# A change to a kernel

A Trainium2 kernel in raw Bass. Each change is traced through the code before it is run; then its result is given, and at the end why.

## The inputs

From the reference program:

~~~python
D_MODEL = 1024
BATCH = 1
SEQ = 256
DEPTH = 2
N_A_LAYERS = DEPTH // 2
N_B_LAYERS = DEPTH - N_A_LAYERS
S5_GROUP = 16
S5_GROUPS = D_MODEL // S5_GROUP
S5_STATE = 64
N_HEADS = 16
HEAD_DIM = D_MODEL // N_HEADS
MOBA_BLOCK = 256
MOBA_TOPK = 3
Q_CHUNK = 32
D_FF = 256 * ((8 * D_MODEL // 3 + 255) // 256)
EPS = 1e-6
NEG = -1e30
kernel_name = 'hybrid_s5_moba_macaron_yoco'
_drawn_inputs = setup_inputs
def setup_inputs(seed: int = 0) -> dict:
    key = jax.random.key(seed)
    ks = jax.random.split(key, 22)
    f32 = jnp.float32
    n_a, n_b = N_A_LAYERS, N_B_LAYERS
    G, P, GC = S5_GROUPS, S5_STATE, S5_GROUP
    def nrm(k, shape, scale):
        return jax.random.normal(k, shape, f32) * scale
    def gain(k, shape):
        return 1.0 + 0.02 * jax.random.normal(k, shape, f32)
    n_idx = jnp.arange(P, dtype=f32)
    return {
        'x': jax.random.normal(ks[0], (BATCH, SEQ, D_MODEL), f32),
        'ffn1_norm': gain(ks[1], (DEPTH, D_MODEL)),
        'ffn1_w_in': nrm(ks[2], (DEPTH, D_MODEL, 2 * D_FF), D_MODEL ** -0.5),
        'ffn1_w_out': nrm(ks[3], (DEPTH, D_FF, D_MODEL), D_FF ** -0.5),
        'mix_norm': gain(ks[4], (DEPTH, D_MODEL)),
        'ffn2_norm': gain(ks[5], (DEPTH, D_MODEL)),
        'ffn2_w_in': nrm(ks[6], (DEPTH, D_MODEL, 2 * D_FF), D_MODEL ** -0.5),
        'ffn2_w_out': nrm(ks[7], (DEPTH, D_FF, D_MODEL), D_FF ** -0.5),
        's5_a_re': -0.5 + 0.01 * jax.random.normal(ks[8], (n_a, G, P), f32),
        's5_a_im': math.pi * n_idx + 0.01 * jax.random.normal(ks[9], (n_a, G, P), f32),
        's5_b_re': nrm(ks[10], (n_a, G, P, GC), (2 * GC) ** -0.5),
        's5_b_im': nrm(ks[11], (n_a, G, P, GC), (2 * GC) ** -0.5),
        's5_c_re': nrm(ks[12], (n_a, G, GC, P), P ** -0.5),
        's5_c_im': nrm(ks[13], (n_a, G, GC, P), P ** -0.5),
        's5_d': nrm(ks[14], (n_a, D_MODEL), 1.0),
        's5_log_step': jax.random.uniform(ks[15], (n_a, G), f32, math.log(1e-3), math.log(1e-1)),
        's5_w_glu': nrm(ks[16], (n_a, D_MODEL, 2 * D_MODEL), D_MODEL ** -0.5),
        'kv_norm': gain(ks[17], (D_MODEL,)),
        'w_kv': nrm(ks[18], (D_MODEL, 2 * D_MODEL), D_MODEL ** -0.5),
        'w_q': nrm(ks[19], (n_b, D_MODEL, D_MODEL), D_MODEL ** -0.5),
        'w_o': nrm(ks[20], (n_b, D_MODEL, D_MODEL), D_MODEL ** -0.5),
        'final_norm': gain(ks[21], (D_MODEL,)),
    }
def setup_inputs(seed=0):
    import zlib
    import numpy as np
    out = dict(_drawn_inputs(seed))
    spreads = {}
    factors = {'ffn1_norm': 4.609,
     'mix_norm': 5.778,
     'ffn2_norm': 5.108,
     's5_a_re': 8.0,
     's5_b_re': 2.77,
     's5_b_im': 2.745,
     's5_c_re': 2.786,
     's5_c_im': 2.774,
     'kv_norm': 7.363,
     'final_norm': 2.751}
    for name, (base, spread) in spreads.items():
        noise = np.random.default_rng([zlib.crc32(name.encode()), seed]).standard_normal(out[name].shape)
        drawn = base * np.exp(spread * noise) if base else spread * noise
        out[name] = __import__('jax').numpy.asarray(drawn.astype(out[name].dtype))
    for name, factor in factors.items():
        out[name] = (out[name] * factor).astype(out[name].dtype)
    return out
~~~

## The kernel

This version passes the check below. Parts that the changes do not touch are left out, as marked.

~~~python
import math
from contextlib import ExitStack
import concourse.bass as bass
from concourse import mybir
ALU = mybir.AluOpType
ACT = mybir.ActivationFunctionType
F32 = mybir.dt.float32
F32R = mybir.dt.float32r
AX_X = mybir.AxisListType.X
P = 128
HP = P // 2
TOK = 256
TT = TOK // P
# ... lines 14 to 16 left out
FT = FF // P
HEADS = 16
HD = D // HEADS
PAIRS = HEADS // 2
SW = P + TOK
# ... lines 22 to 25 left out
STEP = 4
CH = TOK // STEP
NB = 512
HB = NB // 2
KU = 2
UW = KU * NB
RAW = 6
WS = 4
LEAD = 3
WARM = 13
SMALLS = 25
W2_SLOTS = 3
Z_SLOTS = 6
NEG = -1e30
ROUND = 1.5 * 2.0 ** 23
TWO_PI = (6.28125, 0.0019350051879882812, 2.0 * math.pi - 6.28125 - 0.0019350051879882812)
PI_LOW = 3.1415925
PHASES = [
    ("in", 11, DT, 0), ("out", 2, FT, None), ("glu", 4, DT, 0),
    ("in", 11, DT, 1), ("out", 2, FT, None),
    ("k", 2, DT, 0), ("v", 2, DT, 0), ("in", 11, DT, 1), ("out", 2, FT, None),
    ("q", 2, DT, 0), ("o", 2, DT, 1), ("in", 11, DT, 0), ("out", 2, FT, None),
]
# ... lines 49 to 54 stand in the diff
        self.n, self.name, self.blocks, self.kt, self.xbuf = n, name, blocks, kt, xbuf
        self.upb = kt // KU
        self.units = blocks * self.upb
def plan():
    out, unit, block, drained, acts, hid, sq, xt, xs, kq = [], 0, 0, 0, 0, 0, 0, 0, 0, 0
    for n, (name, blocks, kt, xbuf) in enumerate(PHASES):
        p = Phase(n, name, blocks, kt, xbuf)
        p.unit0, p.block0, p.hid0 = unit, block, hid
        p.drained0, p.kq0 = drained, kq
        p.acts0 = acts
        unit, block = unit + p.units, block + blocks
        if name in ("k", "q"):
            kq += TT * blocks
        else:
            drained += TT * blocks
        acts += TT * blocks if name in ("in", "glu") else 0
        hid += blocks if name == "in" else 0
        out.append(p)
    return out
def follow_ups(p, phases, b, j, chained=True):
    if p.n == 0 and b == 1:
        return [(p, 0, j - 2)] if j >= 2 else []
    if p.n == 0 and b == 2:
        return ([(p, 0, j + 2)] if j < 2 else []) + [(p, 1, j)]
# ... lines 79 to 84 stand in the diff
    blocks = [(p, b) for p in phases for b in range(p.blocks)]
    ctx = ExitStack()
    def sb(name, shape, dt=F32, where=None):
        return (where or ctx).enter_context(nc.sbuf_tensor(name, shape, dt))
    def sem(name):
        return ctx.enter_context(nc.semaphore(name))
    with ctx:
        raw = sb("raw", [P, RAW, UW])
        w_hi = sb("w_hi", [P, WS, UW], F32R)
        w_lo = sb("w_lo", [P, WS, UW], F32R)
        x0_hi = sb("x0_hi", [P, DT, TOK], F32R)
        x0_lo = sb("x0_lo", [P, DT, TOK], F32R)
        h = sb("h", [P, TT, D])
        prod = sb("prod", [P, 2, TT, HB])
        act_out = sb("act_out", [P, TT, HB])
        ident = sb("ident", [P, P])
        gains_skip = sb("gains_skip", [P, 8 * DT])
# ... lines 102 to 112 left out
        with ExitStack() as area:
            xt = sb("xt", [P, DT, TOK], F32, area)
        with ExitStack() as area:
# ... lines 116 to 121 left out
            u = sb("u", [P, DT, TOK], F32, area)
# ... lines 123 to 132 left out
        hid_hi = sb("hid_hi", [P, FT, TOK], F32R)
        hid_lo = sb("hid_lo", [P, FT, TOK], F32R)
# ... lines 135 to 140 left out
            c_early = sb("c_early", [P, 2, 2, PPT, STEP + 1, 32], F32, area)
            decay_even = sb("decay_even", [P, PPT, 2, CH], F32, area)
            skip_eye = sb("skip_eye", [P, DT, 32], F32, area)
            with ExitStack() as inner:
                tmp = sb("tmp", [P, 4, GP * S5_J], F32, inner)
            with ExitStack() as inner:
                c_late = sb("c_late", [P, 2, PPT, STEP + 1, 32], F32, inner)
                decay_odd = sb("decay_odd", [P, PPT, 2, CH], F32, inner)
        x1_hi = sb("x1_hi", [P, DT, TOK], F32R)
        x1_lo = sb("x1_lo", [P, DT, TOK], F32R)
        k_sb = sb("k_sb", [P, DT, TOK])
        v_sb = sb("v_sb", [P, TT, HEADS, HD + 1])
        q_sb = sb("q_sb", [P, DT, TOK])
        kq = sb("kq", [P, TT, NB])
        o_tok = sb("o_tok", [P, 2, TT, P])
        mn = sb("mn", [P, HEADS, TT])
        rsum = sb("rsum", [P, 2, 2 * TT])
# ... lines 158 to 163 stand in the diff
        LATE = (1, FINAL)
        SPLIT_IN_S5 = ((2, 0, 0), (2, 0, 1))
        def c_bd(d):
            return c_late if d % 3 == 2 else c_early[:, d % 3]
        def decay(d):
            return decay_odd if d % 2 else decay_even
        def w_blocks(d, cols):
# ... lines 171 to 176 stand in the diff
        def prep_bank(d):
            return 2 * d if d < 2 else TA
        def k_bank(d):
            return TB if d == 1 else TA
        def left(p, b):
            return WS if p.n in LATE and b == p.blocks - 1 else 0
        def bank(gb, tok):
            return 2 * ((gb + 1) % 2) + tok
        def halved(a):
            return a.rearrange("p (c x) -> p c x", c=2)
        landed = [sem(f"landed{i}") for i in range(RAW)]
        hi_done = sem("hi_done")
        lo_done = sem("lo_done")
        unit_used = sem("unit_used")
        tok0_done = sem("tok0_done")
        drained = sem("drained")
        kq_drained = sem("kq_drained")
        act_ready = sem("act_ready")
        hid_turned = sem("hid_turned")
        hid_hi_done = sem("hid_hi_done")
        hid_ready = sem("hid_ready")
# ... lines 198 to 281 left out
        def _(sp):
            def load(gu):
# ... lines 284 to 287 left out
                if gu == 0:
                    for i in range(KU):
                        cols = slice(NB * i, NB * i + NB)
# ... lines 291 to 310 left out
            for q in range(TT):
                for ready, cols in ((left_ready, slice(0, NB)), (right_ready, slice(NB, D))):
# ... lines 313 to 316 left out
        def _(pool):
            pool.memset(ident[:, :], 0.0).then_inc(pool_step, 1)
            pool.memset(mhalf[:, :], -0.5).then_inc(consts, 1)
            pool.wait_ge(pool_step, 1)
            pool.affine_select(out=ident[:, :], in_=ident[:, :], compare_op=ALU.not_equal, fill=1.0,
# ... lines 322 to 331 left out
            pool.tensor_tensor(eye[:, :], ident[:, 0:32], ident[:, 32:64], ALU.add)\
                .then_inc(pool_step, 1)
            for n in range(2, PPT):
                pool.wait_ge(pool_step, 3 + n)
                pool.tensor_tensor(eye[:, :], eye[:, :], ident[:, 32 * n:32 * n + 32], ALU.add)\
# ... lines 337 to 359 left out
            def cmul(o_r, o_i, a_r, a_i, b_r, b_i, t1, t2):
                tt(t1, a_r, b_r, ALU.mult)
                tt(t2, a_i, b_i, ALU.mult)
                tt(o_r, t1, t2, ALU.subtract)
# ... lines 364 to 406 left out
            made["half"], made["turn"] = steps[0], cur
# ... lines 408 to 421 left out
            tt(s(T1), s(T1), s(T2), ALU.subtract)
# ... lines 423 to 429 left out
            last = STEP - 1
            tt(t(2), w2[:, 0, 1], wide(FR), ALU.mult)
            tt(t(3), w2[:, 1, 1], wide(FI), ALU.mult)
            tt(w2[:, 0, last], t(2), t(3), ALU.subtract)
            tt(t(2), w2[:, 0, 1], wide(NFI), ALU.mult)
            tt(t(3), w2[:, 1, 1], wide(FR), ALU.mult)
            tt(w2[:, 1, last], t(2), t(3), ALU.subtract)
# ... lines 437 to 443 left out
            def mask_w(d):
                for g in range(2):
                    cols = slice(S5_J * g, S5_J * g + S5_J)
# ... lines 447 to 462 left out
            pool.wait_ge(unit_used, phases[1].unit0 + phases[1].units - WS)
# ... lines 464 to 476 left out
            pool.wait_ge(unit_used, phases[8].unit0 + phases[8].units)
            for q0, c0, w in ((0, 0, P), (P, P, TOK)):
# ... lines 479 to 481 left out
            for q0, c0, w in ((0, 0, P), (P, P, TOK)):
# ... lines 483 to 495 left out
        def _(act):
            act.dma_start(gains_skip[:, :], io["gains_skip"]).then_inc(par_in, 16)
            act.wait_ge(consts, 1)
            act.activation(act_out[:, 0, 0:TT], mhalf[:, :], ACT.Copy).then_inc(warm, 1)
            act.dma_start(sm[:, 0:3, :].rearrange("p n g -> p (n g)"), io["a_step"]).then_inc(s5_a_in, 16)
            tally = {"sq": 2 * TT}
            def split(gu):
# ... lines 503 to 507 left out
                act.activation(w_hi[:, gu % WS, :], raw[:, gu % RAW, :], ACT.Copy)\
                   .then_inc(hi_done, 1)
            def block_done(p, b, q):
                if q == 0:
                    act.wait_ge(tok0_done, p.block0 + b + 1)
                else:
                    act.wait_ge(unit_used, p.unit0 + (b + 1) * p.upb)
            def gate(p, b):
                for q in range(TT):
                    block_done(p, b, q)
                    if b == 0 and q == 0 and p.name == "in":
                        act.wait_ge(rs_ready, NORM[p.n])
                    if p.block0 + b > 0:
                        act.wait_ge(drained, p.drained0 + TT * (b - 1) + q + 1)
                    act.wait_ge(sq_done, tally["sq"])
                    if p.name == "in":
                        act.activation(act_out[:, q, :], ps[:, bank(p.block0 + b, q), 0:HB],
                                       ACT.Silu, scale=rs[:, q:q + 1]).then_inc(act_ready, 1)
                    else:
# ... lines 527 to 536 stand in the diff
                    act.wait_ge(sq_done, tally["sq"])
                    tally["sq"] += 1
                    act.activation(act_out[:, q, :] if w == HB else
                                   act_out[:, :, :].rearrange("p q x -> p (q x)"),
                                   h[:, q, w * b:w * b + w], ACT.Square,
                                   accum_out=ss[:, q, b:b + 1]).then_inc(sq_done, 1)
            def high_x(n, c):
                act.wait_ge(h_turned, turned[n, c] + 1)
                for gain, buf in X_OF[n]:
                    for i in range(2):
                        d = 2 * c + i
                        act.activation(x_hi[buf][:, d, :],
                                       ps[:, TA + turned[n, c] % 2, i * TOK:i * TOK + TOK],
                                       ACT.Copy, scale=gains[:, gain, d:d + 1]).then_inc(x_hi_done, 1)
            def drain_kq(p, b):
                if b == 0:
                    act.wait_ge(rs_ready, NORM[p.n])
                for q in range(TT):
                    block_done(p, b, q)
                    if p.kq0 or b:
                        act.wait_ge(kq_turned, p.kq0 + TT * b)
                    act.activation(kq[:, q, :], ps[:, bank(p.block0 + b, q), :], ACT.Copy,
                                   scale=rs[:, q:q + 1]).then_inc(kq_drained, 1)
# ... lines 560 to 567 stand in the diff
                if p.name in ("out", "o") and j == 0:
                    squares(p, b, NB)
                if p.n in (4, 8, 10) and j == 1:
                    for c in (2 * b, 2 * b + 1):
                        high_x(p.n, c)
                if p.name in ("k", "q") and j == 0:
                    drain_kq(p, b)
            def dense(n, chained=True):
                p = phases[n]
                for b in range(p.blocks):
# ... lines 578 to 583 stand in the diff
                            input_squares()
                        if n == 0 and b == 1 and j == 1:
                            s5_angles()
                        if n == 1 and b == 1 and 3 <= j < 3 + len(early_masks):
                            early_masks[j - 3]()
            def input_squares():
                act.wait_ge(warm, 1)
                for q in range(TT):
                    act.wait_ge(h_in[q], 16)
                    for c in range(2):
                        if q or c:
                            act.wait_ge(sq_done, 2 * q + c)
                        act.activation(act_out[:, :, :].rearrange("p q x -> p (q x)"),
                                       h[:, q, NB * c:NB * c + NB], ACT.Square,
                                       accum_out=ss[:, q, c:c + 1]).then_inc(sq_done, 1)
            def half_c(d, g):
                if d == 0 and g == 0:
# ... lines 601 to 603 left out
                cols = slice(S5_J * g, S5_J * g + S5_J)
                act.activation(c_bd(d)[:, :, :, :, cols].rearrange("p r g t j -> p r (g t) j"),
                               cp[:, :, PPT * d:PPT * d + PPT, :, :]
                               .rearrange("p r g t j -> p r (g t) j"),
                               ACT.Copy, scale=half[:, g:g + 1]).then_inc(c_ready, 1)
# ... lines 609 to 614 left out
            def split_first(i):
                cols = slice(NB * i, NB * i + NB)
                act.wait_ge(first_in[i], 16)
                act.activation(w_hi[:, 0, cols], raw[:, 0, cols], ACT.Copy)\
                   .then_inc(hi_done if i == KU - 1 else high_first, 1)
            act.wait_ge(par_in, 16)
            for d in range(DT):
                if d % 2 == 0:
                    act.wait_ge(x_in[d // 2], 16)
                act.activation(x_hi[0][:, d, :], xt[:, d, :], ACT.Copy, scale=gains[:, 0, d:d + 1])\
# ... lines 625 to 635 left out
            for i in range(LEAD):
                split(phases[2].unit0 + i)
            def input_tile(d):
                act.wait_ge(hn_turned, d // 2 + 1)
                act.activation(u[:, d, :].rearrange("p (s c) -> p s c", c=CH),
                               ps[:, HN_BANK[d // 2], d % 2 * TOK:d % 2 * TOK + TOK]
                               .rearrange("p (c s) -> p s c", s=STEP),
                               ACT.Copy, scale=gains[:, 1, d:d + 1]).then_inc(u_ready, 1)
            def prep_copy(d):
# ... lines 645 to 647 left out
                for g in range(2):
                    cols = slice(HP * g, HP * g + HP)
                    act.activation(w2_t[:, d % W2_SLOTS, :, :, cols].rearrange("p r s x -> p (r s) x"),
                                   ps[:, prep_bank(d) + g, :].rearrange("p (a x) -> p a x", x=HP),
                                   ACT.Copy).then_inc(prep_copied, 1)
            def k_copy(d):
                act.wait_ge(k_done, d + 1)
                act.activation(k_t[:, d, :, :].rearrange("p s x -> p (s x)"), ps[:, k_bank(d), 0:P],
                               ACT.Copy).then_inc(k_copied, 1)
            def mask_w(d):
                act.wait_ge(prep_done, d - 1)
                act.wait_ge(k_done, d - 1)
                for g in range(2):
                    cols = slice(S5_J * g, S5_J * g + S5_J)
                    act.activation(w_blocks(d, cols), w_columns(d), ACT.Copy, scale=half[:, g:g + 1])\
# ... lines 663 to 667 left out
            def gelu(d):
# ... lines 669 to 671 left out
                act.activation(z_place(d).rearrange("p (c s) -> p c s", s=STEP),
                               ps[:, 4 + d % 2, 0:TOK].rearrange("p (s c) -> p c s", c=CH),
                               ACT.Gelu_apprx_tanh).then_inc(z_ready, 1)
                act.wait_ge(z_ready, d + 1)
                act.activation(x_hi[0][:, d, :], z_place(d), ACT.Copy).then_inc(x_hi_done, 1)
# ... lines 677 to 694 left out
            for n, b, j in SPLIT_IN_S5:
                split(phases[n].unit0 + j + LEAD)
# ... lines 697 to 702 left out
            def exps(i):
                if i >= 2:
                    act.wait_ge(t_done, i - 1)
                for g in range(2):
                    for q, a, w in ((0, 0, P), (1, P, TOK)):
# ... lines 708 to 710 left out
            def pt_copy(i):
# ... lines 712 to 714 left out
                for g in range(2):
                    act.activation(pt[:, i % 2, g, :], ps[:, 2 + g, 0:SW], ACT.Copy)\
                       .then_inc(pt_ready, 1)
            def high_o(i):
                act.wait_ge(o_turned, i + 1)
                act.activation(x_hi[1][:, i, :], ps[:, 5, 0:TOK], ACT.Copy).then_inc(x_hi_done, 1)
            exps(0)
            drain_kq(phases[9], 1)
# ... lines 723 to 733 left out
            for q in range(TT):
                act.wait_ge(end_scaled, q + 1)
                act.wait_ge(end_rs, q + 1)
                act.activation(fin[:, q, 0:NB], fin[:, q, 0:NB], ACT.Copy, scale=rs[:, q:q + 1])\
                   .then_inc(left_ready, 1)
        @block.vector
        def _(dve):
# ... lines 741 to 745 left out
            def split(gu):
# ... lines 747 to 749 left out
                dve.tensor_tensor(w_lo[:, gu % WS, :], raw[:, gu % RAW, :],
                                  w_hi[:, gu % WS, :].bitcast(F32), ALU.subtract)\
# ... lines 752 to 757 left out
            def low_x(src, dst, d, gain=None):
                tally["x"] += 1
                dve.wait_ge(x_hi_done, tally["x"])
                if gain is None:
                    ins = dve.tensor_tensor(dst[1][:, d, :], src, dst[0][:, d, :].bitcast(F32),
                                            ALU.subtract)
                else:
                    ins = dve.scalar_tensor_tensor(dst[1][:, d, :], src, gains[:, gain, d:d + 1],
                                                   dst[0][:, d, :].bitcast(F32),
                                                   ALU.mult, ALU.subtract)
                ins.then_inc(x_ready, 1)
            def low_turned(n, c):
                dve.wait_ge(x_hi_done, tally["x"] + 2 * len(X_OF[n]))
                for gain, buf in X_OF[n]:
                    for i in range(2):
                        low_x(ps[:, TA + turned[n, c] % 2, i * TOK:i * TOK + TOK],
                              (x_hi[buf], x_lo[buf]), 2 * c + i, gain)
            def gated(p, b):
                for q in range(TT):
# ... lines 777 to 786 stand in the diff
                        cols = slice(HB * b, HB * b + HB)
                        link(dve.tensor_tensor(prod[:, 0, q, :], ps[:, bank(gb, q), 0:HB],
                                               act_out[:, q, :], ALU.mult))
# ... lines 790 to 801 stand in the diff
                    cols = slice(NB * b, NB * b + NB)
                    dve.scalar_tensor_tensor(h[:, q, cols], ps[:, bank(p.block0 + b, q), :],
                                             0.5 if p.name == "out" else 1.0, h[:, q, cols],
                                             ALU.mult, ALU.add).then_inc(drained, 1)
            def values(p, b):
                if b == 0:
                    dve.wait_ge(rs_ready, NORM[p.n])
                for q in range(TT):
                    block_done(p, b, q)
                    dve.tensor_scalar(v_sb[:, q, HEADS // 2 * b:HEADS // 2 * (b + 1), 0:HD],
                                      ps[:, bank(p.block0 + b, q), :]
                                      .rearrange("p (n x) -> p n x", x=HD),
                                      rs[:, q:q + 1], None, ALU.mult).then_inc(drained, 1)
            def turned_kq(p, b):
                for c in range(2):
                    t = p.kq0 + 2 * b + c
                    d = 4 * b + 2 * c
                    dve.wait_ge(kq_turned, t + 1)
                    dst = (k_sb if p.name == "k" else q_sb)[:, d:d + 2, :]
                    dve.tensor_scalar(dst.rearrange("p f x -> p (f x)"), ps[:, KT + c, :],
                                      1.0 if p.name == "k" else HD ** -0.5, None, ALU.mult)\
                       .then_inc(kq_ready, 1)
# ... lines 824 to 831 stand in the diff
                    residual(p, b)
                if p.n in (4, 8, 10) and j == 1:
                    for c in (2 * b, 2 * b + 1):
                        low_turned(p.n, c)
                if p.name == "v" and j == 0:
                    values(p, b)
                if p.name in ("k", "q") and j == 1:
                    turned_kq(p, b)
            def score_banks(i):
                return (0, 1) if i % 2 else (6, 7)
            def bias_min(i):
                dve.wait_ge(s_done, i + 1)
                dve.wait_ge(ds_ready, 2 * i + 2)
                if i >= 2:
                    dve.wait_ge(exp_done, 4 * (i - 1))
                for g in range(2):
                    n = 2 * i + g
                    for q, a, w in ((0, 0, P), (1, P, TOK)):
                        dve.tensor_tensor_reduce(out=sc[:, i % 2, g, a:a + w],
                                                 in0=ps[:, score_banks(i)[g], a:a + w],
                                                 in1=ds[:, n, a:a + w], scale=-1.0, scalar=3.0e38,
                                                 op0=ALU.add, op1=ALU.min,
                                                 accum_out=mn[:, n, q:q + 1]).then_inc(mn_ready, 1)
            def dense(n, chained=True):
                p = phases[n]
                for b in range(p.blocks):
# ... lines 858 to 863 stand in the diff
                            split(p.unit0 + b * p.upb + j + LEAD)
                        if n == 9 and b == 1 and j == 3:
                            bias_min(0)
            def split_first(i):
                cols = slice(NB * i, NB * i + NB)
                if i == KU - 1:
                    dve.wait_ge(hi_done, 1)
                else:
                    dve.wait_ge(high_first, 1)
                dve.tensor_tensor(w_lo[:, 0, cols], raw[:, 0, cols], w_hi[:, 0, cols].bitcast(F32),
                                  ALU.subtract).then_inc(lo_done if i == KU - 1 else low_first, 1)
            def half_table(a):
                w, n = CH // 2, GP // 2
                groups = slice(n * a, n * a + n)
                turn = [sm[:, i, groups].unsqueeze(2).broadcast_to([P, n, w]) for i in made["turn"]]
                part = [tmp[:, k, :].rearrange("p (g c) -> p g c", c=w) for k in range(2)]
                low, high = slice(0, w), slice(w, CH)
                def first(t, i, k):
# ... lines 882 to 885 left out
                    elif t is rotc:
                        dve.wait_ge(turns_done, 2 * a + 1)
                    link(dve.tensor_tensor(part[k], t[:, groups, low], turn[i], ALU.mult))
                def second(t, op):
                    dve.tensor_tensor(t[:, groups, high], part[0], part[1], op).then_inc(turns_done, 1)
                return [lambda: first(rotc, 0, 0), lambda: first(rots, 1, 1),
                        lambda: second(rotc, ALU.subtract),
                        lambda: first(rotc, 1, 0), lambda: first(rots, 0, 1),
# ... lines 894 to 906 left out
            p = phases[1]
            right = slice(NB, D)
            dve.wait_ge(sq_done, sq_at[1][0])
            link(dve.tensor_scalar(end_ms[:, 0, :], ss[:, :, 0], 1.0 / D, EPS, ALU.mult, ALU.add))
            for q in range(TT):
                block_done(p, 1, q)
                dve.scalar_tensor_tensor(h[:, q, right], ps[:, bank(p.block0 + 1, q), :], 0.5,
                                         h[:, q, right], ALU.mult, ALU.add).then_inc(drained, 1)
                dve.wait_ge(drained, p.drained0 + TT + q + 1)
                link(dve.tensor_tensor_reduce(out=prod[:, :, 0, :], in0=halved(h[:, q, right]),
# ... lines 917 to 923 left out
                for c in range(2):
                    dve.tensor_scalar(hn[:, q, NB * c:NB * c + NB], h[:, q, NB * c:NB * c + NB],
                                      rs[:, q:q + 1], None, ALU.mult).then_inc(hn_ready, 1)
                for i in range(LEAD):
                    if (q == 0) == (i == 0):
                        split(phases[2].unit0 + i)
# ... lines 930 to 934 left out
            def scan_tile(d):
# ... lines 936 to 944 left out
                dve.tensor_tensor(rot_in[:, :, 0, :], rot_a[:, :, 0, :], rot_b[:, :, 1, :],
                                  ALU.subtract)\
# ... lines 947 to 965 left out
                dve.tensor_tensor(states[:, b, :, 1, :], rot_a[:, :, 1, :], rot_b[:, :, 0, :],
                                  ALU.subtract).then_inc(st_ready, 1)
# ... lines 968 to 977 left out
            for n, b, j in SPLIT_IN_S5:
                split(phases[n].unit0 + j + LEAD)
# ... lines 980 to 995 left out
            turned_kq(phases[9], 1)
            for i in range(PAIRS + 2):
# ... lines 998 to 1001 left out
                if i >= 2:
                    low_x(ps[:, 5, 0:TOK], (x_hi[1], x_lo[1]), i - 2)
# ... lines 1004 to 1007 left out
            for q in range(TT):
                dve.tensor_tensor(fin[:, q, 0:NB], h[:, q, 0:NB], last_gain[:, 0:NB], ALU.mult)\
# ... lines 1010 to 1012 left out
            right = slice(NB, D)
            p = phases[FINAL]
            for q in range(TT):
                block_done(p, 1, q)
                link(dve.scalar_tensor_tensor(h[:, q, right], ps[:, bank(p.block0 + 1, q), :], 0.5,
                                              h[:, q, right], ALU.mult, ALU.add))
                link(dve.tensor_tensor_reduce(out=prod[:, :, 0, :], in0=halved(h[:, q, right]),
                                              in1=halved(h[:, q, right]), scale=1.0, scalar=0.0,
                                              op0=ALU.mult, op1=ALU.add,
                                              accum_out=ss[:, q, 1:2]))
                dve.scalar_tensor_tensor(end_ms[:, 1, q:q + 1], ss[:, q, 1:2], 1.0 / D,
                                         end_ms[:, 0, q:q + 1], ALU.mult, ALU.add)\
                   .then_inc(end_mean, 1)
                dve.wait_ge(end_rs, q + 1)
                dve.scalar_tensor_tensor(fin[:, q, right], h[:, q, right], rs[:, q:q + 1],
                                         last_gain[:, right], ALU.mult, ALU.mult)\
                   .then_inc(right_ready, 1)
        @block.tensor
# ... lines 1031 to 1048 stand in the diff
                    before = (p.n, c - 2) if c >= 2 else ({4: 2, 8: 4, 10: 8}[p.n], c + 2)
                    pe.wait_ge(x_ready, bank_read[before])
                for i in range(2):
                    for q in range(TT):
                        d = 2 * c + i
                        last = pe.transpose(ps[:, TA + t % 2, i * TOK + q * P:i * TOK + q * P + P],
                                            h[:, q, d * P:d * P + P], ident[:, :])
                last.then_inc(h_turned, 1)
            def turn_kq(p, b):
                pe.wait_ge(kq_drained, p.kq0 + TT * (b + 1))
                for c in range(2):
                    t = p.kq0 + 2 * b + c
                    if t >= 2:
                        pe.wait_ge(kq_ready, t - 1)
                    for i in range(2):
                        for q in range(TT):
                            a = (2 * c + i) * P
                            last = pe.transpose(ps[:, KT + c, i * TOK + q * P:i * TOK + q * P + P],
# ... lines 1067 to 1074 stand in the diff
                if p.n in (4, 8, 10) and j == 0:
                    pe.wait_ge(drained, p.drained0 + TT * (b + 1))
                    for c in (2 * b, 2 * b + 1):
                        turn_h(p, c)
                if p.name in ("k", "q") and j == 0:
                    turn_kq(p, b)
            def unit(p, b, j, toks=range(TT)):
                gu = p.unit0 + b * p.upb + j
                gb = p.block0 + b
                hi, lo = (hid_hi, hid_lo) if p.name == "out" else (x_hi[p.xbuf], x_lo[p.xbuf])
                if gu:
                    pe.wait_ge(lo_done, gu + 1)
                if p.name == "out" and b == 0:
                    pe.wait_ge(hid_ready, phases[p.n - 1].hid0 + j + 1)
                for q in toks:
                    if j == 0 and gb >= 2:
                        before, c = blocks[gb - 2]
                        if before.name in ("k", "q"):
                            pe.wait_ge(kq_drained, before.kq0 + TT * c + q + 1)
                        else:
                            pe.wait_ge(drained, before.drained0 + TT * c + q + 1)
                    o = ps[:, bank(gb, q), :]
                    for i in range(KU):
# ... lines 1098 to 1106 left out
                        a = slice(i * NB, i * NB + NB)
                        mm(o, x, w_hi[:, gu % WS, a], k == 0, False)
                        mm(o, x, w_lo[:, gu % WS, a], False, False)
                        last = mm(o, xl, w_hi[:, gu % WS, a], False, k == p.kt - 1)
                    if q == 0 and j == p.upb - 1:
                        last.then_inc(tok0_done, 1)
                if TT - 1 in toks:
                    last.then_inc(unit_used, 1)
            def dense(n, chained=True):
                p = phases[n]
                for b in range(p.blocks):
                    late = p.upb - left(p, b)
                    if (n, b) == (2, 0):
                        continue
                    for j in range(p.upb):
                        if j == late:
                            for q in range(TT):
                                for i in range(late, p.upb):
                                    unit(p, b, i, (q,))
                        if j >= late:
                            continue
# ... lines 1128 to 1133 stand in the diff
                pe.wait_ge(kq_ready, 4 + i // 2 + 1)
                if i == 1:
                    pe.wait_ge(kq_drained, phases[9].kq0 + TT)
                if i >= 2:
                    pe.wait_ge(mn_ready, 4 * (i - 1))
                for q, a, w in ((0, 0, P), (1, P, TOK)):
                    for g in range(2):
                        rows = slice(HD * g, HD * g + HD)
                        last = mm(ps[:, ((0, 1) if i % 2 else (6, 7))[g], a:a + w],
                                  q_sb[rows, i, q * P:q * P + P], k_sb[rows, i, 0:w], True, True)
                last.then_inc(s_done, 1)
            pe.wait_ge(consts, 2)
            for i in range(WARM):
                mm(ps[:, TB, 0:P], ident[:, :], ident[:, :], True, True)
            dense(0, False)
            dense(1)
            def prepare(d):
# ... lines 1151 to 1155 left out
                if d == 1:
                    pe.wait_ge(drained, phases[2].drained0)
                for r in range(2):
                    for t in range(STEP):
                        a = (STEP * r + t) * HP
                        for g in range(2):
                            rows = slice(HP * g, HP * g + HP)
                            last = pe.transpose(ps[:, prep_bank(d) + g, a:a + HP],
                                                w2_bd[rows, d % 2, r, t, :, :]
                                                .rearrange("p g j -> p (g j)"), ident[rows, rows])
                last.then_inc(prep_done, 1)
            def prepare_k(d):
# ... lines 1168 to 1174 left out
                for g in range(PPT):
                    rows = slice(32 * g, 32 * g + 32)
                    for r in range(2):
                        last = mm(ps[rows, k_bank(d), 0:P],
# ... lines 1179 to 1181 left out
                for g in range(PPT):
                    rows = slice(32 * g, 32 * g + 32)
                    last = mm(ps[rows, k_bank(d), 0:32], ident[rows, rows], skip_eye[rows, d, :],
                              False, True)
                last.then_inc(k_done, 1)
            def chunk_inputs(d):
# ... lines 1188 to 1191 left out
                for r in range(2):
                    for t in range(STEP):
                        for g in range(PPT):
                            rows = slice(32 * g, 32 * g + 32)
                            last = mm(ps[:, g, r * CH:r * CH + CH], w2_t[rows, d % W2_SLOTS, r, t, :],
                                      u[rows, d, t * CH:t * CH + CH], t == 0, t == STEP - 1)
                last.then_inc(v_done, 1)
            def direct_outputs(d):
# ... lines 1200 to 1205 left out
                for t in range(STEP):
                    for g in range(PPT):
                        rows = slice(32 * g, 32 * g + 32)
                        mm(ps[rows, 4 + b, t * CH:TOK], k_t[rows, d, t, :],
                           u[rows, d, 0:TOK - t * CH], t == 0, False)
            def state_outputs(d):
                b = d % 2
                pe.wait_ge(st_ready, 2 * (d + 1))
                for t in range(STEP):
                    for r in range(2):
                        for g in range(PPT):
                            rows = slice(32 * g, 32 * g + 32)
                            last = mm(ps[rows, 4 + b, t * CH + 1:t * CH + CH],
                                      c_bd(d)[:, r, g, t + 1, :],
                                      states[:, b, g, r, 0:CH - 1], False, r == 1)
                last.then_inc(y_done, 1)
            def turn_hn(q):
                for d in range(DT):
                    if d % 4 == 0:
                        pe.wait_ge(hn_ready, TT * q + d // 4 + 1)
                    a = d % 2 * TOK + q * P
                    last = pe.transpose(ps[:, HN_BANK[d // 2], a:a + P], hn[:, q, d * P:d * P + P],
                                        ident[:, :])
                    if q and d % 2:
                        last.then_inc(hn_turned, 1)
# ... lines 1231 to 1233 left out
            for i in range(2):
                mm(ps[:, HN_BANK[3], P:2 * P], ident[:, :], ident[:, :], True, True)
# ... lines 1236 to 1239 left out
            for d in range(DT):
# ... lines 1241 to 1245 left out
                if d == DT - 1:
                    pe.wait_ge(v_read, DT)
                    unit(phases[2], 0, 0)
                    unit(phases[2], 0, 1)
# ... lines 1250 to 1252 left out
            unit(phases[2], 0, 2)
            unit(phases[2], 0, 3)
# ... lines 1255 to 1257 left out
            def turn_probs(i):
                pe.wait_ge(exp_done, 4 * (i + 1))
                if i == 0:
                    pe.wait_ge(kq_drained, phases[9].kq0 + 2 * TT)
                else:
                    pe.wait_ge(pt_ready, 2 * i)
                for g in range(2):
                    for a in range(3):
                        last = pe.transpose(ps[:, 2 + g, a * P:a * P + P],
                                            pr[:, i % 2, g, a * P:a * P + P], ident[:, :])
                last.then_inc(t_done, 1)
            def head_output(i):
# ... lines 1270 to 1275 left out
                for g in range(2):
                    for q in range(TT):
                        a = (2 * q + g) * (HD + 1)
                        for c in range(q + 1):
                            last = mm(ps[:, 4, a:a + HD + 1], pt[:, i % 2, g, (q + c) * P:(q + c + 1) * P],
                                      v_sb[:, c, 2 * i + g, :], c == 0, c == q)
                last.then_inc(o_done, 1)
            def turn_output(i):
# ... lines 1284 to 1288 left out
                for q in range(TT):
                    last = pe.transpose(ps[:, 5, q * P:q * P + P], o_tok[:, i % 2, q, :], ident[:, :])
                last.then_inc(o_turned, 1)
            turn_kq(phases[9], 1)
# ... lines 1293 to 1304 left out
def kernel(**inputs):
# ... lines 1306 to 1310 left out
    def stream(w, halves):
        r, c = w.shape
        if halves:
            w = w.reshape(r // P, P, 2, c // NB, HB).transpose(3, 1, 0, 2, 4)
        else:
            w = w.reshape(r // P, P, c // NB, NB).transpose(2, 1, 0, 3)
# ... lines 1317 to 1322 left out
    arrays = {
        "x": _np.ascontiguousarray(x["x"][0].reshape(TT, P, D)),
        "xt": _np.ascontiguousarray(x["x"][0].T.reshape(DT, P, TOK).transpose(1, 0, 2)),
# ... lines 1326 to 1348 left out
    return _np.ascontiguousarray(got.reshape(1, TOK, D))
~~~

## The check

Each version is built for the chip and then run in the instruction-level simulator with its race detector on. The run must end, and the outputs must be finite and agree with the reference within bounds. A version can fail by a data race, a semaphore race, a deadlock, NaN or inf, wrong values, a read of memory that it has not written, or a refusal by the build. The simulator fills memory that was never written with NaN and refuses most reads of bytes that still belong to an earlier tile. The race detector takes semaphore waits and drains, with what follows from them, as order. Queue order serves between TensorE's matmuls and transposes, except in the row-tile case below; on another engine it does not order a compute instruction's write after an earlier compute instruction's read, whatever the distance. It also counts as data races, when nothing orders them, two engines on one PSUM bank and 32-partition quadrant, reads included; two matmuls from different row tiles of one tiling mode into one bank and quadrant; and two Pool instructions in which different Q7 cores both read or both write the same 16 partitions, the cores being counted from each operand's start partition. A wait on an engine's compute instruction covers its earlier compute instructions. Most reads of SBUF or PSUM bytes last written under another tensor's name are refused, padding included.

## Change 1, to the kernel above

~~~diff
--- before.py
+++ after.py
@@ -49,6 +49,8 @@
 WEIGHTS = ("in0", "out0", "glu", "in1", "out1", "k", "v", "in2", "out2", "q", "o", "in3", "out3")
 X_OF = {2: [(2, 1)], 4: [(3, 0), (4, 1)], 8: [(5, 0)], 10: [(6, 0)]}
 FINAL = 12
+BATCH = 4
+BATCHES = (0, 4, 8)
 TABLE_AT = (1, 3, 5, 7, 9, 11, 12, 13, 14, 15, 16, 17)
 class Phase:
     def __init__(self, n, name, blocks, kt, xbuf):
@@ -79,6 +81,30 @@
     if b:
         return [(p, b - 1, j)]
     return [(phases[p.n - 1], phases[p.n - 1].blocks - 1, j)] if chained else []
+def batch_behind(p, phases, b):
+    if p.name == "in" and b in BATCHES[1:]:
+        return p, range(b - BATCH, b)
+    if p.name == "out" and b == 0:
+        f = phases[p.n - 1]
+        return f, range(BATCHES[-1], f.blocks)
+    return p, range(0)
+def high_behind(p, phases, b, j):
+    if p.name == "in" and b in BATCHES[1:] and j >= 2:
+        first = b - BATCH + 2 * (j - 2)
+        return [(p, first), (p, first + 1)]
+    if p.name == "out" and b == 0 and j in (2, 3):
+        f = phases[p.n - 1]
+        first = BATCHES[-1] + 2 * (j - 2)
+        return [(f, c) for c in range(first, min(first + 2, f.blocks))]
+    return []
+def low_behind(p, phases, b, j):
+    if p.name == "in" and b in BATCHES[1:] and j == 3:
+        return [(p, b - BATCH)]
+    if p.name == "in" and b - 1 in BATCHES[1:] and j >= 1:
+        return [(p, b - 1 - BATCH + j)]
+    if p.name == "out" and b == 0 and 3 <= j < 3 + phases[p.n - 1].blocks - BATCHES[-1]:
+        return [(phases[p.n - 1], BATCHES[-1] + j - 3)]
+    return []
 def trunk(nc, io, out):
     phases = plan()
     units = [(p, v) for p in phases for v in range(p.units)]
@@ -158,6 +184,8 @@
         last_gain = sb("last_gain", [P, D])
         x_hi, x_lo = (x0_hi, x1_hi), (x0_lo, x1_lo)
         fin = sb("fin", [P, TT, D])
+        sb("pad2", [P, 56])
+        prod2 = sb("prod2", [P, 2, TT, HB])
         ps = ctx.enter_context(nc.psum_tensor("ps", [P, 8, 512], F32))
         KT, TA, TB = 4, 6, 7
         HN_BANK = (4, 5, 6, 7)
@@ -171,6 +199,14 @@
             return w2_bd[:, d % 2, :, :, :, cols].rearrange("p r s g j -> p (r s) g j")
         def w_columns(d):
             return w2[:, :, :, PPT * d:PPT * d + PPT, :].rearrange("p r s g j -> p (r s) g j")
+        def prod_of(b):
+            i = b % BATCH
+            return prod[:, i] if i < 2 else prod2[:, i - 2]
+        def halves(a):
+            return a.rearrange("p (b h x) -> p b h x", h=2, x=HP)
+        def turned_block(b):
+            at, col = KT + b % BATCH // 2 * 2, b % 2 * HB
+            return ps[:, at:at + 2, col:col + HB].rearrange("p h (b x) -> p b h x", x=HP)
         def z_place(d):
             i = d % Z_SLOTS
             return prod[:, i // TT, i % TT, :] if i < 2 * TT else act_out[:, i - 2 * TT, :]
@@ -527,10 +563,9 @@
                         act.activation(act_out[:, q, :], ps[:, bank(p.block0 + b, q), HB:NB],
                                        ACT.Sigmoid).then_inc(act_ready, 1)
             def high_hidden(p, b):
-                hb = p.hid0 + b
-                act.wait_ge(hid_turned, hb + 1)
-                act.activation(hid_hi[:, 2 * b:2 * b + 2, :].rearrange("p f x -> p (f x)"),
-                               ps[:, KT + hb % 2, :], ACT.Copy).then_inc(hid_hi_done, 1)
+                act.wait_ge(hid_turned, p.hid0 + min(b // BATCH * BATCH + BATCH, p.blocks))
+                act.activation(halves(hid_hi[:, 2 * b:2 * b + 2, :].rearrange("p f x -> p (f x)")),
+                               turned_block(b), ACT.Copy).then_inc(hid_hi_done, 1)
             def squares(p, b, w):
                 for q in range(TT):
                     act.wait_ge(drained, p.drained0 + TT * b + q + 1)
@@ -560,8 +595,6 @@
             def after(p, b, j):
                 if p.name in ("in", "glu") and j == 0:
                     gate(p, b)
-                if p.name == "in" and j == 2:
-                    high_hidden(p, b)
                 if p.name == "glu" and j == 1:
                     squares(p, b, HB)
                     high_x(p.n, b)
@@ -578,6 +611,8 @@
                     for j in range(p.upb):
                         for done in follow_ups(p, phases, b, j, chained):
                             after(*done)
+                        for turned_one in high_behind(p, phases, b, j):
+                            high_hidden(*turned_one)
                         if j < p.upb - (LEAD if n == 1 and b else 0) and (n, b, j) not in SPLIT_IN_S5:
                             split(p.unit0 + b * p.upb + j + LEAD)
                         if n == 0 and b == 0 and j == 3:
@@ -777,10 +812,11 @@
                     dve.wait_ge(act_ready, p.acts0 + TT * b + q + 1)
                     gb = p.block0 + b
                     if p.name == "in":
-                        hb = p.hid0 + b
-                        if hb >= 2:
-                            dve.wait_ge(hid_turned, hb - 1)
-                        dve.scalar_tensor_tensor(prod[:, hb % 2, q, :], ps[:, bank(gb, q), HB:NB],
+                        if b >= BATCH:
+                            dve.wait_ge(hid_turned, p.hid0 + b - BATCH + 1)
+                        elif p.hid0:
+                            dve.wait_ge(hid_turned, p.hid0)
+                        dve.scalar_tensor_tensor(prod_of(b)[:, q, :], ps[:, bank(gb, q), HB:NB],
                                                  rs[:, q:q + 1], act_out[:, q, :],
                                                  ALU.mult, ALU.mult).then_inc(drained, 1)
                     else:
@@ -790,12 +826,11 @@
                         dve.tensor_tensor(h[:, q, cols], h[:, q, cols], prod[:, 0, q, :], ALU.add)\
                            .then_inc(drained, 1)
             def low_hidden(p, b):
-                hb = p.hid0 + b
-                dve.wait_ge(hid_hi_done, hb + 1)
-                dve.tensor_tensor(hid_lo[:, 2 * b:2 * b + 2, :].rearrange("p f x -> p (f x)"),
-                                  ps[:, KT + hb % 2, :],
-                                  hid_hi[:, 2 * b:2 * b + 2, :].rearrange("p f x -> p (f x)")
-                                  .bitcast(F32), ALU.subtract).then_inc(hid_ready, 1)
+                dve.wait_ge(hid_hi_done, p.hid0 + min(b // 2 * 2 + 2, p.blocks))
+                dve.tensor_tensor(halves(hid_lo[:, 2 * b:2 * b + 2, :].rearrange("p f x -> p (f x)")),
+                                  turned_block(b),
+                                  halves(hid_hi[:, 2 * b:2 * b + 2, :].rearrange("p f x -> p (f x)")
+                                         .bitcast(F32)), ALU.subtract).then_inc(hid_ready, 1)
             def residual(p, b):
                 for q in range(TT):
                     block_done(p, b, q)
@@ -824,8 +859,6 @@
             def after(p, b, j):
                 if p.name in ("in", "glu") and j == 0:
                     gated(p, b)
-                if p.name == "in" and j == 2:
-                    low_hidden(p, b)
                 if p.name == "glu" and j == 1:
                     low_turned(p.n, b)
                 if p.name in ("out", "o") and j == 0:
@@ -858,6 +891,8 @@
                     for j in range(p.upb):
                         for done in follow_ups(p, phases, b, j, chained):
                             after(*done)
+                        for turned_one in low_behind(p, phases, b, j):
+                            low_hidden(*turned_one)
                         if n == 1 and p.upb * b + j in TABLE_AT:
                             last_turn[TABLE_AT.index(p.upb * b + j)]()
                         if j < p.upb - (LEAD if n == 1 and b else 0) and (n, b, j) not in SPLIT_IN_S5:
@@ -1031,18 +1066,25 @@
         def _(pe):
             def mm(o, w, x, start, stop):
                 return pe.matmul(o, w, x, start=start, stop=stop, skip_group_check=True)
-            def turn_hidden(p, b):
-                hb = p.hid0 + b
-                pe.wait_ge(drained, p.drained0 + TT * (b + 1))
-                if hb >= 2:
-                    pe.wait_ge(hid_ready, hb - 1)
-                if p.n == 7 and b < 2:
+            def turn(at, col, src):
+                for r in range(2):
+                    rows = slice(HP * r, HP * r + HP)
+                    last = pe.transpose(ps[:, at + r, col:col + HP], src[rows, :], ident[rows, rows])
+                return last
+            def turn_hidden(f, batch):
+                if not batch:
+                    return
+                pe.wait_ge(drained, f.drained0 + TT * (batch[-1] + 1))
+                if f.hid0 + batch[0]:
+                    pe.wait_ge(hid_ready, f.hid0 + batch[0])
+                if f.n == 7 and batch[0] == 0:
                     pe.wait_ge(kq_ready, 4)
-                for f in range(2):
-                    for q in range(TT):
-                        last = pe.transpose(ps[:, KT + hb % 2, f * TOK + q * P:f * TOK + q * P + P],
-                                            prod[:, hb % 2, q, f * P:f * P + P], ident[:, :])
-                last.then_inc(hid_turned, 1)
+                for b in batch:
+                    for i in range(2):
+                        for q in range(TT):
+                            last = turn(KT + b % BATCH // 2 * 2, b % 2 * HB + (2 * i + q) * HP,
+                                        prod_of(b)[:, q, i * P:i * P + P])
+                    last.then_inc(hid_turned, 1)
             def turn_h(p, c):
                 t = turned[p.n, c]
                 if c >= 2 or p.n != 2:
@@ -1067,8 +1109,6 @@
                                                 kq[:, q, a:a + P], ident[:, :])
                     last.then_inc(kq_turned, 1)
             def after(p, b, j):
-                if p.name == "in" and j == 1:
-                    turn_hidden(p, b)
                 if p.name == "glu" and j == 0:
                     pe.wait_ge(drained, p.drained0 + TT * (b + 1))
                     turn_h(p, b)
@@ -1128,6 +1168,8 @@
                         unit(p, b, j)
                         for done in follow_ups(p, phases, b, j, chained):
                             after(*done)
+                        if j == 1:
+                            turn_hidden(*batch_behind(p, phases, b))
                         if n == 9 and b == 1 and j >= 2:
                             scores(j - 2)
             def scores(i):
~~~

### Trace

1. The diff, in order.
- Constants: `BATCH = 4`, `BATCHES = (0, 4, 8)`. An "in" phase's 11 blocks become batches 0-3, 4-7 and 8-10.
- Helpers: `batch_behind`, `high_behind`, `low_behind` say when PE, ACT and DVE do turning, high copy and low copy.
- SBUF: `pad2` (224 bytes) and `prod2` (4096 bytes) after `fin`.
- Views: `prod_of`, `halves`, `turned_block` (banks 4-7).
- ACT `high_hidden`: waits for `hid_turned` of a whole batch, and reads two banks. Its call moves from `after` to `dense`.
- DVE `gated`: new `hid_turned` waits and slot. `low_hidden`: waits for `hid_hi_done` of a pair; its call moves.
- PE `turn_hidden`: a batch per call, in 64-row halves, called at `j == 1`.

2. Does the layout come back right? `turn` writes `src[rows, :]` for r=0 to bank `at` and r=1 to `at+1`, at column `b%2*256 + (2*i+q)*64`. The largest is 256+192+64 = 512, so a bank is filled exactly. `turned_block` takes two banks by 256 columns as `p b h x`, b=2i+q, h=r, x<64. `halves` places this at (2i+q)*128 + r*64 + x in the flat 512, which is feature tile i, token q*128+r*64+x. That is the old layout, so values agree. `ident[rows, rows]` for rows 64-127 is a diagonal block of the identity, and `prepare` uses the same 64-row form.

3. Do the two row tiles meet in one bank and quadrant? Row tile 0 writes banks 4 and 6, row tile 64 writes 5 and 7. Blocks b and b+1 of a pair share a bank only within one row tile. `hid_turned` is raised on the last r=1 transpose; does it cover r=0? The Trainium skill's TensorE page says MATMULs start and complete in program order, and the check lets a wait cover earlier instructions.

4. Counts on the three engines, hid0=0.
At "in" b=4, j=1, PE waits `drained` 2*4 = 8, written by `gated(3)` at DVE's b=4, j=0, then turns 0-3, raising `hid_turned` to 4. ACT at b=4, j=2 runs `high_hidden` 0 and 1 (wait 4), at j=3 2 and 3. DVE at b=4, j=3 runs low 0 (wait `hid_hi_done` 2); at b=5, j=1..3 `b - 1 - BATCH + j` gives 1, 2, 3. At b=8 PE waits `hid_ready` 4, met by low 3 at b=5, j=3. Blocks 4-7 follow, with lows 4 at b=8 and 5-7 at b=9.
At "out" b=0, j=1, PE waits `drained` for block 10 and `hid_ready` 8. `gated(10)` stands at DVE's out j=0. High: 8, 9 at j=2 and 10 at j=3 through `min(first + 2, f.blocks)`. Low: 8, 9, 10 at j=3, 4, 5. Every block is done once, in order.

5. Can these waits form a cycle? ACT at (4,2) waits for PE's unit (4,1) and turning; that unit's split was issued at (3,2), three units earlier (`+ LEAD`). DVE's part of it likewise. PE's `drained` needs `gated(3)`, which needs ACT's gate at (4,0), before the new wait. In "out", unit j waits `hid_ready` hid0+j+1: units 0 and 1 need blocks 0 and 1, long done; unit 8 needs block 8, whose low copy is at j=3. DVE's splits by then reach unit 5 or 6, and PE's units 2-5 need only blocks 2-5. No cycle. The inner wait lines of `split` are left out. The late-unit rule touches only the last block of phases 1 and 12, while the turning is in block 0. Phase 0's odd `follow_ups` place `gated(0)` at b=1, j=2 and `gated(1)` at b=2, all before b=4.

6. Is a `prod` slot overwritten early? `gated(4)` writes slot 0 after `hid_turned` hid0+1, `gated(10)` slot 2 after hid0+7, which is block 6's turning. For b<4 in a later phase, `elif p.hid0` waits for all earlier turnings. DVE queue order does not order a write after a read, so DVE's own glu read of `prod[:, 0, q, :]` before phase 3's slot 0 needs a chain: the read raises `drained`, PE's `turn_h` waits for that, phase 3 consumes the turned x, raises `tok0_done`, ACT raises `act_ready`, and `gated` waits for it. The z tiles in slots 0 and 1 feed the glu input and are closed by the same chain. Phase 1's reduction into `prod[:, :, 0, :]` comes after low 10, which waits `hid_hi_done`, behind `hid_turned`.

7. Do ACT and DVE meet in a bank? Pair 0,1 is in banks 4,5 and pair 2,3 in 6,7. Low 0 waits `hid_hi_done` 2, so ACT has left 4,5 and reads only 6,7; low 2 waits 4. Block 10 waits `min(12, 11)`. ACT's next batch waits `hid_turned`, behind which PE waited `hid_ready` for all earlier lows. PE writes a batch only after that same wait, and ACT reads only after the entire batch.

8. Banks 6 and 7 are new to the hidden path. Earlier users: WARM in bank 7 is PE's own and lies behind the `drained` wait by way of `tok0_done`. Phase 2's `turn_h` reads feed phase 3's x, which must be whole before `gated(0)`. Phase 4's reads for buffer 1 are phase 7's input; the score banks are consumed before the "o" phase ends, and phase 10's reads feed phase 11. Phase 5's `turn_kq` uses banks 4,5: `f.n == 7 and batch[0] == 0` still waits `kq_ready` 4. Later users (`turn_hn`, `turn_h` of 4 and 8, `turn_kq` of q) follow "out" block 0, whose unit 10 waited for the eleventh `hid_ready`. The x waits inside `unit` are left out.

9. Are the operands legal? ACT and DVE read three free dimensions; the Trainium skill's SBUF page gives a 4-D step layout with the partition count apart, and its DVE page names three 3-D patterns for tensor_tensor. The advanced page allows a read of several PSUM banks in one instruction. DVE has one PSUM input, and outputs are SBUF.

10. Is `prod2` clear of the S5 areas, which reuse addresses after `hid_lo` while phase 0 runs? After `hid_lo`: 16384+8192+8320+8192+4096+2048+128+32+4096+8192 = 59680, plus 224 = 59904, so `prod2` starts there. The printed part of the S5 area is 10240+2048+1024+8192 = 21504; lines 135-140 are left out, so its end and the space total cannot be formed. Nothing printed shows an overlap. Each `prod2` byte is written by `gated` before PE reads it, on `drained`.

11. Weighing: no count, bank, slot or layout was found wrong. The riskiest new access is PE's write of banks 6,7, shared with `turn_h` and with ACT and DVE; it closes on `pe.wait_ge(hid_ready, f.hid0 + batch[0])` and on the x that the phase consumes. What is left open is the placement of `prod2` against unseen areas, and total space. The forecast is a pass.

Verdict before the run: it passes the check (chance of passing: 83 in 100).

### Result

The version passed the check. It also gave the right result on a Trainium2 chip.

## Why change 1 passed

A near version failed with a data race:

~~~text
PsumBankConflict: PSUM bank conflict (core 0): Activation READ(ps) and the earlier PE WRITE(ps) both use PSUM bank 4, partitions 0-31, and nothing orders them: the earlier instruction is PE instruction #244 and engine Activation is only synchronized with PE instructions through #237.
Prior Instruction I-4772 :  PE Matmult out=[dt.float32@ps_set+2496:[[4096, 128], [1, 64]]] in=[dt.float32@ident_set:[[128, 64], [1, 64]], dt.float32@prod_set+896:[[1024, 64], [1, 128]]] start_tensor_calc=True stop_tensor_calc=True is_transpose=True tile_size=(64, 128) tile_position=(0, 0) 
[cut]
~~~

From that version to this one (the hunks that bear on the fault; 3 others are left out):

~~~diff
--- before.py
+++ after.py
@@ -555,6 +564,5 @@
                                        ACT.Sigmoid).then_inc(act_ready, 1)
             def high_hidden(p, b):
-                hb = p.hid0 + b
-                act.wait_ge(hid_turned, hb + 1)
+                act.wait_ge(hid_turned, p.hid0 + min(b // BATCH * BATCH + BATCH, p.blocks))
                 act.activation(halves(hid_hi[:, 2 * b:2 * b + 2, :].rearrange("p f x -> p (f x)")),
                                turned_block(b), ACT.Copy).then_inc(hid_hi_done, 1)
@@ -820,6 +827,5 @@
                            .then_inc(drained, 1)
             def low_hidden(p, b):
-                hb = p.hid0 + b
-                dve.wait_ge(hid_hi_done, hb + 1)
+                dve.wait_ge(hid_hi_done, p.hid0 + min(b // 2 * 2 + 2, p.blocks))
                 dve.tensor_tensor(halves(hid_lo[:, 2 * b:2 * b + 2, :].rearrange("p f x -> p (f x)")),
                                   turned_block(b),
~~~

The weak place is that two blocks now share PSUM banks. `turned_block` puts blocks 0 and 1 in banks 4 and 5, side by side at columns 0 and 256. The message states the deciding rule, and the PSUM page agrees: two engines may not use one bank and 32-partition quadrant unordered, even at disjoint columns.

The near version's `high_hidden` waited only for `hb + 1`, that is, its own block. The PE write named, `ps_set+2496`, is 4*512 + 448: bank 4, columns 448-511. Its source `prod_set+896` is slot 1, q=1, upper 128 columns, so it is block 1's r=0 transpose with i=1, q=1. A block takes 8 transposes; with ACT synchronized through #237 as block 0's last, #244 is block 1's seventh. The reader is likely ACT's copy of block 0.

Here `p.hid0 + min(b // BATCH * BATCH + BATCH, p.blocks)` makes ACT wait for the whole batch. In `low_hidden`, `min(b // 2 * 2 + 2, p.blocks)` makes DVE wait until ACT has finished the pair, closing the like ACT/DVE conflict (not run). PE's next batch waits on `hid_ready` for every earlier low copy.

The trace in hindsight. The forecast was right. Step 7 decided it: low 0 waits `hid_hi_done` 2, and ACT "reads only after the entire batch", exactly what the near version lacked. Step 11 ranks the sharing of banks 6 and 7 with other users as riskiest, while the near failure lay inside a pair, on bank 4. Step 10 rests on left-out lines 135-140; the inner waits of `split` (step 5) and the x waits in `unit` (step 8) were also unseen. The pass settles those doubts, the space total and the placement of `prod2` for this checker; the chip run gave the right result too.

To carry over. When a change packs several blocks' transposes into one PSUM bank, check that each reader waits for the last write and the last other engine's read of that whole bank and quadrant, not only of its own columns.
